# A change to a kernel

A Trainium2 kernel in Tile. Each change is traced through the code before it is run; then its result is given, and at the end why.

## The inputs

From the reference program:

~~~python
D_MODEL = 1024
BATCH = 1
SEQ = 2048
DEPTH = 1
CHUNK = 64
N_LEFT_CHUNKS = 8
A_HEADS = 8
A_HEAD_DIM = 64
A_WIDTH = A_HEADS * A_HEAD_DIM
REL_CLIP = 128
R_HEADS = 8
R_KEY_DIM = 64
R_VAL_DIM = 128
R_QK_WIDTH = R_HEADS * R_KEY_DIM
R_V_WIDTH = R_HEADS * R_VAL_DIM
ROPE_BASE = 10000.0
NORM_EPS = 1e-6
GN_EPS = 1e-5
NEG_INF = -1e30
IN_SPLITS = (A_WIDTH, A_WIDTH, A_WIDTH, A_WIDTH, R_QK_WIDTH, R_QK_WIDTH, R_V_WIDTH, R_V_WIDTH, D_MODEL, D_MODEL)
IN_WIDTH = 4 * A_WIDTH + 2 * R_QK_WIDTH + 2 * R_V_WIDTH + 2 * D_MODEL
kernel_name = "hybrid_chunk_attn_retention_gated"
_drawn_inputs = setup_inputs
def setup_inputs(seed: int = 0) -> dict:
    key = jax.random.key(seed)
    ks = jax.random.split(key, 10)
    x = jax.random.normal(ks[0], (BATCH, SEQ, D_MODEL), jnp.float32)
    norm_gain = 1.0 + 0.01 * jax.random.normal(ks[1], (DEPTH, D_MODEL), jnp.float32)
    w_in = jax.random.normal(ks[2], (DEPTH, D_MODEL, IN_WIDTH), jnp.float32) * D_MODEL ** -0.5
    rel_bias = 0.5 * jax.random.normal(ks[3], (DEPTH, A_HEADS, 2 * REL_CLIP + 1), jnp.float32)
    gn_gain = 1.0 + 0.01 * jax.random.normal(ks[4], (DEPTH, R_V_WIDTH), jnp.float32)
    w_out_attn = jax.random.normal(ks[5], (DEPTH, A_WIDTH, D_MODEL), jnp.float32) * A_WIDTH ** -0.5
    w_out_ret = jax.random.normal(ks[6], (DEPTH, R_V_WIDTH, D_MODEL), jnp.float32) * R_V_WIDTH ** -0.5
    w_out = jax.random.normal(ks[7], (DEPTH, D_MODEL, D_MODEL), jnp.float32) * D_MODEL ** -0.5
    final_gain = 1.0 + 0.01 * jax.random.normal(ks[8], (D_MODEL,), jnp.float32)
    return {"x": x, "norm_gain": norm_gain, "w_in": w_in, "rel_bias": rel_bias,
            "gn_gain": gn_gain, "w_out_attn": w_out_attn, "w_out_ret": w_out_ret,
            "w_out": w_out, "final_gain": final_gain}
def setup_inputs(seed=0):
    import zlib
    import numpy as np
    out = dict(_drawn_inputs(seed))
    spreads = {}
    factors = {'norm_gain': 7.951, 'rel_bias': 5.108, 'gn_gain': 8.0, 'final_gain': 5.996}
    for name, (base, spread) in spreads.items():
        noise = np.random.default_rng([zlib.crc32(name.encode()), seed]).standard_normal(out[name].shape)
        drawn = base * np.exp(spread * noise) if base else spread * noise
        out[name] = __import__('jax').numpy.asarray(drawn.astype(out[name].dtype))
    for name, factor in factors.items():
        out[name] = (out[name] * factor).astype(out[name].dtype)
    return out
~~~

## The kernel

This version passes the check below. Parts that the changes do not touch are left out, as marked.

~~~python
from collections import deque
from contextlib import ExitStack
import numpy as np
import concourse.bass as bass
import concourse.tile as tile
from concourse import mybir
from concourse._compat import with_exitstack
from concourse.masks import make_identity
F32 = mybir.dt.float32
F32R = mybir.dt.float32r
BF16 = mybir.dt.bfloat16
I32 = mybir.dt.int32
AF = mybir.ActivationFunctionType
ALU = mybir.AluOpType
AX = mybir.AxisListType
PSUM = bass.MemoryType.PSUM
DRAM = bass.MemoryType.DRAM
P = 128
SEQ = 2048
DM = 1024
CHUNK = 64
HEADS = 8
HD = 64
DV = 128
B = 512
NB = SEQ // B
T = 256
WIN = 640
ROPE_BASE = 10000.0
NORM_EPS = 1e-6
GN_EPS = 1e-5
MASK = 1e30
RSQRT_MAGIC = 1597463007.0
C_QA, C_KA, C_VA, C_GA = 0, 512, 1024, 1536
C_QR, C_KR, C_VR, C_GR = 2048, 2560, 3072, 4096
C_MA, C_MR = 5120, 6144
ORDERS = {"p": (0, 4, 1, 2, 3, 5, 6), "g": (0, 1, 2, 4, 3, 5, 6)}
FRONT = (0, 3, 5, 1, 2, 4, 6)
AHEAD = 3
PARTS = 8
RAWS = 3
SUMS = 3
LO_LAG = 4
CS = 6
E_PROJ = 23
E_ATT = 16
E_RET = 22
E_MRG = 23
PR_BUFS = 4
ATT_FILLS = (1.0, 1.0)
PV_LAG = 3
RET_FILLS = (2.1, 2.3)
ROT_LATE = 10
PUT = 6
RAW_LEADS = (9, 8)
TR_LATER = 16
YR_FROM = 14
YR_EVERY = 8
ONE = 31
@with_exitstack
def hybrid_kernel(
    ctx: ExitStack,
    tc: tile.TileContext,
    x: bass.AP,
    norm_gain: bass.AP,
    w_in: bass.AP,
    rel_rev: bass.AP,
    gn_gain: bass.AP,
    w_out_attn: bass.AP,
    w_out_ret: bass.AP,
    w_out: bass.AP,
    final_gain: bass.AP,
    rot_k: bass.AP,
    rot_q: bass.AP,
    dmask: bass.AP,
    kdecay: bass.AP,
    onehot: bass.AP,
    out: bass.AP,
):
    nc = tc.nc
    gammas = [1.0 - 2.0 ** (-5.0 - h) for h in range(HEADS)]
    const = ctx.enter_context(tc.tile_pool(name="const", bufs=1))
    res = ctx.enter_context(tc.tile_pool(name="res", bufs=1))
    wp = ctx.enter_context(tc.tile_pool(name="wp", bufs=1))
    small = ctx.enter_context(tc.tile_pool(name="small", bufs=4))
    ps_acc = ctx.enter_context(tc.tile_pool(name="ps_acc", bufs=4, space=PSUM))
    dram = ctx.enter_context(tc.tile_pool(name="dram", bufs=1, space=DRAM))
    phase = [None]
    epool, xpool = [None], [None]
    def r32(ap):
        return ap.bitcast(F32)
    def ACC(name):
        return ps_acc.tile([P, 512], F32, tag="acc", name=name)
    def C(name, dt=F32):
        return wp.tile([P, 512], dt, tag="c", bufs=CS, name=name)
    def E(name, dt=F32, shape=(P, 512)):
        return epool[0].tile(list(shape), dt, tag="e", name=name)
    def TR(name):
        return xpool[0].tile([P, 512], F32, tag="tr", name=name)
    def D(name, shape, dt=F32):
        return dram.tile(list(shape), dt, name=name)
    def open_phase(name, e_bufs, tr_bufs=0):
        st = ExitStack()
        phase[0] = st
        epool[0] = st.enter_context(tc.tile_pool(name=f"e_{name}", bufs=e_bufs, reuse_waits="tile"))
        if tr_bufs:
            xpool[0] = st.enter_context(
                tc.tile_pool(name=f"tr_{name}", bufs=tr_bufs, space=PSUM, reuse_waits="tile")
            )
        return st
    class Ordered:
        def __init__(self, engine):
            self.engine = engine
        def __getattr__(self, name):
            op = getattr(self.engine, name)
            def call(*a, **k):
                return tc.keep_in_program_order(op(*a, **k))
            return call
    strict = [True]
    class Sometimes(Ordered):
        def __getattr__(self, name):
            return super().__getattr__(name) if strict[0] else getattr(self.engine, name)
    pe, act, dve, pool = Ordered(nc.tensor), Sometimes(nc.scalar), Sometimes(nc.vector), Sometimes(nc.gpsimd)
    dma = Ordered(nc.sync).dma_start
    ident = const.tile([P, P], F32, name="ident")
    make_identity(nc, ident)
    gn = const.tile([P, HEADS], F32, name="gn")
    ng = const.tile([P, 8], F32, name="ng")
    NOH = 2 * ONE + 1
    ohr = const.tile([P, NOH], F32R, name="ohr")
    flip = const.tile([P, P], F32, name="flip")
    R = [
        [res.tile([P, 4, B], F32R, tag=f"r{m}{n}", name=f"r{m}{n}") for n in range(2)]
# ... lines 134 to 139 left out
    krscr = [[D(f"krs_{c}_{b}", [2, 2, 4, 32, 2, T], F32R) for b in range(NB)] for c in range(2)]
    qrscr = [[D(f"qrs_{c}_{b}", [2, 4, 32, 2, 2, T], F32R) for b in range(NB)] for c in range(2)]
    kdscr = [[D(f"kds_{p}_{b}", [P, 2, 2, T], F32R) for b in range(NB)] for p in range(4)]
    vrscr = [[D(f"vrs_{h}_{b}", [P, 4, 2, DV], F32R) for b in range(NB)] for h in range(HEADS)]
# ... lines 144 to 167 left out
        for _ in range(3):
# ... lines 169 to 171 left out
    def split(dst_h, dst_l, src, eng=None):
        act.copy(dst_h, src)
        (eng or dve).tensor_tensor(dst_l, src, r32(dst_h), ALU.subtract)
    PRODUCTS = [(0, "b11", "x"), (4, "t2", "y"), (5, "t3", "v"), (1, "b21", "x"),
                (3, "t1", "z"), (2, "t4", "w"), (6, "b22", "z")]
    def to_parts(m, k, t, eng=None):
        split(R[m][0][:, k, :], R[m][1][:, k, :], t, eng)
# ... lines 179 to 185 left out
    def later(n, fn):
        order[0] += 1
        deferred.append((steps[0] + n, order[0], fn))
        deferred.sort(key=lambda e: e[:2])
    def put(lag, dst, src):
        later(lag, lambda: dma(dst, src))
    def soon(n, fn):
        later(n, fn) if ahead[0] else fn()
    def flush():
        while deferred:
            deferred.pop(0)[2]()
    class Chunk:
        def __init__(self, job, c):
            self.job, self.c = job, c
            self.raw, self.parts, self.b = None, {}, None
            self.ps, self.started, self.done, self.got = {}, set(), set(), {}
        def load(self, js=None):
            self.raw = self.raw or []
            for j in range(self.job.kh) if js is None else js:
                raw = wp.tile([P, 4, T], F32, tag="raw", bufs=RAWS, name=f"raw_{self.job.name}_{self.c}_{j}")
                (dma if self.job.resident else act.dma_start)(raw, self.job.stream(self.c, j))
                self.raw.append(raw)
        def half(self, j, c):
            if self.job.paired[self.c]:
                return self.raw[j].rearrange("p k (i h c) -> p k h i c", i=4, h=2)[:, :, c]
            return self.raw[j][:, :, c * P:(c + 1) * P]
        def shaped(self, t):
            return t.rearrange("p k (i c) -> p k i c", i=4) if self.job.paired[self.c] else t
        def make(self, key, src, eng):
            name = f"{self.job.name}_{self.c}_{key}"
            ws = [wp.tile([P, 4, P], F32R, tag="p", bufs=PARTS, name=f"w{i}_{name}") for i in "hl"]
            wh, wl = (self.shaped(w) for w in ws)
            act.copy(wh, src)
            soon(LO_LAG if strict[0] else 0, lambda: eng.tensor_tensor(wl, src, r32(wh), ALU.subtract))
            self.parts[key] = ws
        def matmuls(self, o, ws, rs, start, stop):
            for k in range(4):
                mm = lambda a, b, first, last: pe.matmul(
                    o, a[:, k, :], b[:, k, :], start=first, stop=last, skip_group_check=True
                )
                mm(ws[0], rs[0], start and k == 0, False)
                mm(ws[0], rs[1], False, False)
                mm(ws[1], rs[0], False, stop and k == 3)
                if k < 3:
                    yield
        def bank(self, name):
            if name not in self.ps:
                self.ps[name] = ACC(f"ps_{self.job.name}_{self.c}_{name}")
            return self.ps[name]
    SUMS_OF = (("t1", "b12", "b11"), ("t2", "b22", "t1"), ("t3", "b12", "b22"), ("t4", "b21", "t2"))
    SUM_AT = {
# ... lines 237 to 240 left out
    class Strassen(Chunk):
        def sum(self, dst, one, two, ring=None):
            b = self.b
            if dst in b:
                return
            name = f"{dst}_{self.job.name}_{self.c}"
            t = wp.tile([P, 4, P], F32, tag="t", bufs=SUMS, name=name) if ring is None else \
                ring(name).rearrange("p (k c) -> p k c", k=4)
            b[dst] = self.shaped(t)
            pool.tensor_tensor(b[dst], b[one], b[two], ALU.subtract)
        def sums(self, n):
            if self.b is None:
                self.b = {f"b{j + 1}{c + 1}": self.half(j, c) for j in range(2) for c in range(2)}
            for s in SUMS_OF if self.c >= self.job.front else ():
                if s[0] in SUM_AT[self.job.orders[self.c] if strict[0] else "loose"].get(n, ()):
                    self.sum(*s)
        def prepare(self, n):
            self.sums(n)
            for s in SUMS_OF:
                if s[0] == PRODUCTS[n][1]:
                    self.sum(*s)
            late = pool if n in self.job.lo_pool or self.c < self.job.front and n == 6 else dve
            self.make(n, self.b[PRODUCTS[n][1]], late)
        def product(self, n):
# ... lines 265 to 273 left out
            if n == 0:
                self.u2 = C(f"u2_{name}")
                act.copy(self.u2, ps["x"])
            elif n == 1:
                dve.tensor_tensor(self.u2, ps["y"], self.u2, ALU.add)
# ... lines 279 to 293 left out
    class Plain(Chunk):
        def at(self, n):
            kh = self.job.kh
            return n // (2 * kh), n // kh % 2, n % kh
        def prepare(self, n):
            c, i, j = self.at(n)
            if i == 0:
                self.make((c, j), self.half(j, c), dve)
        def product(self, n):
            job = self.job
            c, i, j = self.at(n)
            ws = self.parts[c, j] if i == 0 else self.parts.pop((c, j))
            o = self.bank((c, i))
            yield from self.matmuls(o, ws, R[job.resident[i, j]], j == 0, j == job.kh - 1)
            if j == job.kh - 1:
                job.epilogue(self.c, i, c, o, self.got.pop((c, i)))
        def before(self, n):
            c, i, _ = self.at(n)
            self.got[c, i] = self.job.before(self.c, i, c)
# ... lines 313 to 332 left out
    def prime(n):
        while ready[0] < min(n, len(seq)):
            _, ch, k = seq[ready[0]]
            ch.prepare(k)
            ready[0] += 1
            if ahead[0] and strict[0] and ready[0] + 1 < len(seq):
                _, ch, k = seq[ready[0] + 1]
                if isinstance(ch, Strassen):
                    ch.sums(k)
    def dense(jobs):
# ... lines 343 to 346 left out
        for at, (job, ch, n) in enumerate(seq):
            if isinstance(ch, Strassen):
                begins.setdefault(ch, at)
        sooner = {at - lead: (ch, [j]) for ch, at in begins.items() for j, lead in enumerate(RAW_LEADS)}
        for at, (job, ch, n) in enumerate(seq):
# ... lines 352 to 366 left out
    def step():
        steps[0] += 1
        while deferred and deferred[0][0] <= steps[0]:
            deferred.pop(0)[2]()
        try:
            next(stream[0])
        except StopIteration:
            while deferred:
                deferred.pop(0)[2]()
            return False
        return True
    def fill(n):
        credit[0] += n
        while credit[0] >= 1.0 and steps[0] < limit[0] and step():
            credit[0] -= 1.0
        credit[0] = min(credit[0], 1.0)
    def run_to(n):
        while steps[0] < n and step():
            pass
    def deviation(ss, rs, y, tmp, v):
        dve.scalar_tensor_tensor(v, ss[:, :, 0], DM * NORM_EPS, ss[:, :, 1], ALU.add, ALU.add)
        dve.tensor_scalar(tmp.bitcast(I32), v.bitcast(I32), 1, None, ALU.logical_shift_right)
        dve.tensor_scalar(y.bitcast(I32), tmp.bitcast(I32), -1.0, RSQRT_MAGIC, ALU.mult, ALU.add)
        for n in range(3):
            dve.scalar_tensor_tensor(tmp, y, -0.5, v, ALU.mult, ALU.mult)
            dve.tensor_tensor(tmp, tmp, y, ALU.mult)
            dve.scalar_tensor_tensor(rs if n == 2 else y, tmp, 1.5, y, ALU.add, ALU.mult)
    def start_up():
# ... lines 395 to 399 left out
        raws = [wp.tile([P, 4, T], F32, tag="raw", bufs=RAWS, name=f"raw_f{n}") for n in range(3)]
# ... lines 401 to 406 left out
        def rows(xs, tok, t):
            for f in range(2):
                dma(xs[t][f], x[0, tok + t * P:tok + (t + 1) * P, 512 * f:512 * f + 512])
        def quarter(c, key):
            j, h = int(key[1]) - 1, int(key[2]) - 1
            dma(ch[c].b[key], w_cols(w_in, jobs[0].cols[c], 2, j)[:, :, h * P:(h + 1) * P])
        ss = {i: small.tile([P, 4, 2], F32, tag="ss", bufs=2, name=f"ss_{i}") for i in "ab"}
        nn = {i: [small.tile([P, 4], F32, tag=f"n{v}", bufs=2, name=f"n{v}_{i}") for v in range(4)] for i in "ab"}
        def squares(xs, i, t, on_dve=False):
            for f in range(2):
                junk = junks[on_dve].bitcast(BF16)[:, 512 * f:512 * f + 512]
                if on_dve:
                    dve.tensor_tensor_reduce(
                        junk, xs[t][f], xs[t][f], 1.0, 0.0, ALU.mult, ALU.add, ss[i][:, t, f:f + 1]
                    )
                else:
                    act.activation(junk, xs[t][f], AF.Square, accum_out=ss[i][:, t, f:f + 1])
        def chain(i, t0, t1):
            deviation(ss[i][:, t0:t1], *(n[:, t0:t1] for n in nn[i]))
        def scale(xs, i, t, f, on_act=False):
            r = nn[i][0][:, t:t + 1]
            if on_act:
                act.mul(xs[t][f], xs[t][f], r)
            else:
                dve.tensor_scalar(xs[t][f], xs[t][f], r, None, ALU.mult)
        def turn(ps, k, xs, f, ts=range(4)):
            for t in ts:
                pe.transpose(ps[:, t * P:(t + 1) * P], xs[t][f][:, k * P:(k + 1) * P], ident)
        def hi(m, k, ps, g):
            act.activation(R[m][0][:, k, :], ps, AF.Copy, scale=ng[:, g:g + 1])
        def lo(m, k, ps, g):
            dve.scalar_tensor_tensor(
                R[m][1][:, k, :], ps, ng[:, g:g + 1], r32(R[m][0][:, k, :]), ALU.mult, ALU.subtract
            )
# ... lines 441 to 507 left out
        def other(k):
            p21[k] = ACC(f"p21_{k}")
            turn(p21[k], k, xb, 0)
# ... lines 511 to 518 left out
        def combine(k):
            g, g2 = ng[:, k:k + 1], ng[:, 4 + k:5 + k]
            act.activation(a21[k], p21[k], AF.Copy, scale=g)
            dve.scalar_tensor_tensor(s3[k], p21[k], g, a11[k], ALU.mult, ALU.subtract)
            dve.scalar_tensor_tensor(s2[k], p22[k], g2, s3[k], ALU.mult, ALU.add)
# ... lines 524 to 565 left out
    def second_half(at):
        ss = small.tile([P, 8, 2], F32, tag="ss8", bufs=1, name="ss8")
        rs = small.tile([P, 8], F32, tag="rs8", bufs=1, name="rs8")
        def norm(t):
            xs = [E(f"xn_{t}_{f}") for f in range(2)]
            for f in range(2):
                dma(xs[f], x[0, 2 * B + t * P:2 * B + (t + 1) * P, 512 * f:512 * f + 512])
            def squares(f):
                act.activation(xs[f], xs[f], AF.Square, accum_out=ss[:, t, f:f + 1])
            for f in range(2):
                later(10 + 3 * f, lambda f=f: squares(f))
        def chain():
            tiny = TR("tiny")
            y = tiny[:, 0:8]
            tmp, v = (small.tile([P, 8], F32, tag=f"{n}8", bufs=1, name=f"{n}8") for n in "tv")
            deviation(ss, rs, y, tmp, v)
# ... lines 582 to 586 left out
            def fetch(i, f):
                a = tiles[i, f] = E(f"xs_{k}_{i}_{f}", shape=(P, 4, P))
                rows = x[0, (2 + i) * B:(3 + i) * B, 512 * f + k * P:512 * f + (k + 1) * P]
                dma(a, rows.rearrange("(t p) c -> p t c", p=P))
                later(8, lambda: scale(i, f))
            def scale(i, f):
                a = tiles[i, f]
                for t in range(4):
                    later(t // 2, lambda t=t: act.mul(a[:, t], a[:, t], rs[:, 4 * i + t:4 * i + t + 1]))
                later(6, lambda: turn(i, f))
            def turn(i, f):
                a = tiles[i, f]
                ps = TR(f"pst_{k}_{i}_{f}")
                for t in range(4):
                    pe.transpose(ps[:, t * P:(t + 1) * P], a[:, t, :], ident)
                a = tiles[i, f] = a.rearrange("p t c -> p (t c)")
                later(1, lambda: act.activation(a, ps, AF.Copy, scale=ng[:, 4 * f + k:4 * f + k + 1]))
            def store(m, t, lag):
                put(lag + 4, cscr[m][k], t)
            def first():
                s1 = tiles["s1"] = E(f"s1_{k}")
                pool.tensor_tensor(s1, tiles[1, 0], tiles[1, 1], ALU.add)
                store(2, tiles[1, 1], 2)
                store(3, s1, 4)
            def second():
                a11 = tiles[0, 0]
                s2 = tiles["s2"] = E(f"s2_{k}")
                dve.tensor_tensor(s2, tiles["s1"], a11, ALU.subtract)
                dve.tensor_tensor(tiles[1, 0], tiles[1, 0], a11, ALU.subtract)
                store(0, a11, 2)
                store(4, s2, 4)
                store(5, tiles[1, 0], 4)
            def third():
                a12 = tiles[0, 1]
                s4 = E(f"s4_{k}")
                pool.tensor_tensor(s4, a12, tiles["s2"], ALU.subtract)
                store(1, a12, 2)
                store(6, s4, 4)
# ... lines 625 to 633 left out
    def refill(m, k, src, lag, low=None):
        wh, wl = R[m][0][:, k, :], R[m][1][:, k, :]
        dma(r32(wl), src)
        later(lag, lambda: act.copy(wh, r32(wl)))
        later(lag + 2, lambda: (low or dve).tensor_tensor(wl, r32(wl), r32(wh), ALU.subtract))
    def reload(n):
        m, at = PRODUCTS[n][0], ORDERS["p"].index(n)
        for k in range(4):
            t = 4 * at + k
            later(1, lambda k=k, t=t: refill(m, k, cscr[m][k], 7 + 4 * t // 3 - 4 * at, pool if t % 3 == 2 else dve))
    def w_cols(w, col, n, j):
        rows = w.shape[1] // n
        return w[0, rows * j:rows * j + rows, col:col + T].rearrange("(k p) f -> p k f", p=P)
    def w_stream(w, cols, n=2):
        def stream(c, j):
            return w_cols(w, cols[c], n, j)
        return stream
    def turned(src, name):
        tr = TR(name)
        for t in range(4):
            pe.transpose(tr[:, t * P:(t + 1) * P], src[:, t * P:(t + 1) * P], ident)
        return tr
    def halves(t):
        return r32(t).rearrange("p (u n) -> p u n", u=2)
    def two(name, shape=(P, 512)):
        return [E(f"{n}_{name}", F32R, shape) for n in "hl"]
    def ep_qa(cc, b, j, src, ps):
        p = 2 * cc + j
        def go():
            qh, ql = two(f"qa_{b}_{p}")
            act.mul(qh, src, -0.125)
            def rest():
                dve.scalar_tensor_tensor(ql, src, -0.125, r32(qh), ALU.mult, ALU.subtract)
                put(PUT, r32(qascr[p][b][:, :, 0, :]), halves(qh))
                put(PUT, r32(qascr[p][b][:, :, 1, :]), halves(ql))
            soon(2, rest)
        go() if ps else soon(1, go)
    def ep_ka(cc, b, j, src, ps):
        p = 2 * cc + j
        def go():
            kh, kl = two(f"ka_{b}_{p}")
            act.copy(kh, src)
            def rest():
                dve.tensor_tensor(kl, src, r32(kh), ALU.subtract)
                for i in range(2):
                    put(PUT, r32(kascr[2 * p + i][b][0:64, :]), r32(kh[64 * i:64 * i + 64, :]))
                    put(PUT, r32(kascr[2 * p + i][b][64:128, :]), r32(kl[64 * i:64 * i + 64, :]))
            soon(2, rest)
        go() if ps else soon(1, go)
    def plain(src, ps, name):
        if not ps:
            return src
        t = E(name)
        act.copy(t, src)
        return t
    def ep_va(cc, b, j, src, ps):
        p = 2 * cc + j
        v = plain(src, ps, f"vat_{b}_{p}")
        def rest():
            tr = turned(v, f"trva_{b}_{p}")
            pv = tr.rearrange("p (t i d) -> p i t d", t=4, i=2)
            vt = [E(f"vat_{b}_{p}_{i}", F32R, (P, 4, P)) for i in range(2)]
            def high(i):
                act.copy(vt[i][:, :, 0:HD], pv[:, i])
            def low(i):
                dve.tensor_tensor(vt[i][:, :, HD:P], pv[:, i], r32(vt[i][:, :, 0:HD]), ALU.subtract)
                put(PUT, r32(vascr[2 * p + i][b]), r32(vt[i]).rearrange("p t c -> p (t c)"))
            for i in range(2):
                later(1 + i, lambda i=i: high(i))
                later(3 + i, lambda i=i: low(i))
        later(7, rest)
    tables = {}
    def load_tables(kind, cc, b):
        two_ = (rot_k[cc], kdecay[cc]) if kind == "k" else (rot_q[0, cc], rot_q[1, cc])
        tables[kind, cc, b] = [E(f"cs_{kind}_{cc}_{b}_{n}") for n in range(2)]
        for t, src in zip(tables[kind, cc, b], two_):
            dma(t, src[:, b * B:(b + 1) * B])
# ... lines 711 to 722 left out
            def cross(n):
                dve.tensor_tensor(ts[n], xs[1 - n], s, ALU.mult)
            def own(n):
                dve.tensor_tensor(xs[n], xs[n], c, ALU.mult)
            def both(n):
                dve.tensor_tensor(xs[n], xs[n], ts[n], ALU.add if n else ALU.subtract)
# ... lines 729 to 735 left out
    def parted(xs, nm, at, eng, dst):
        ws = {}
        def high(n):
            ws[n] = two(f"{nm}_{n}")
            act.copy(ws[n][0], xs[n])
        def low(n):
            eng.tensor_tensor(ws[n][1], xs[n], r32(ws[n][0]), ALU.subtract)
            for i in range(2):
                put(PUT, dst(i, n), halves(ws[n][i]))
        for n in range(2):
            later(at + n, lambda n=n: high(n))
            later(at + 4 + 2 * n, lambda n=n: low(n))
    def queries(cc, b, xs, nm, late):
        parted(xs, nm, late + 9, dve, lambda i, h: r32(qrscr[cc][b][:, :, :, h, i]).rearrange("u i c t -> (i c) u t"))
    def keys(cc, b, xs, nm, late):
        parted(xs, nm, late + 9, pool, lambda i, h: r32(krscr[cc][b][:, i, :, :, h]).rearrange("u i c t -> (i c) u t"))
        def turn(u):
# ... lines 753 to 759 left out
            def high(n):
                kt.append(E(f"kdt_{nm}_{u}_{n}", F32R, (P, 2, 2, P)))
                act.copy(kt[n][:, :, :, 0:HD], pk[:, 2 * n:2 * n + 2])
            def low(n):
                dve.tensor_tensor(
                    kt[n][:, :, :, HD:P], pk[:, 2 * n:2 * n + 2], r32(kt[n][:, :, :, 0:HD]), ALU.subtract
                )
                put(PUT, r32(kdscr[2 * cc + n][b][:, u]), r32(kt[n]).rearrange("p i t c -> p i (t c)"))
# ... lines 768 to 772 left out
    def ep_vr(cc, b, j, src, ps):
# ... lines 774 to 776 left out
        def rest():
            tr = turned(v, f"trvr_{nm}")
            pv = tr.rearrange("p (t d) -> p t d", t=4)
            sm = small.tile([P, 4], F32, tag="vsum", name=f"vsum_{nm}")
            vc = v.rearrange("p (t d) -> p t d", t=4)
            vv = []
            def centred():
                dve.tensor_reduce(sm, pv, AX.X, ALU.add)
                dve.scalar_tensor_tensor(
                    vc, sm.unsqueeze(2).broadcast_to([P, 4, DV]), -1.0 / DV, pv, ALU.mult, ALU.add,
                )
            def high():
                vv.extend(two(f"vr_{nm}", (P, 4, DV)))
                act.copy(vv[0], vc)
            def low():
                pool.tensor_tensor(vv[1], vc, r32(vv[0]), ALU.subtract)
                for n in range(2):
                    put(PUT, r32(vrscr[h][b][:, :, n, :]), r32(vv[n]))
# ... lines 795 to 799 left out
        def epilogue(cc, b, j, src, ps):
            nm = f"g_{steps[0]}_{b}_{cc}_{j}"
            g = C(nm) if ps or silu else src
            def squashed():
                act.activation(g, src, AF.Tanh, scale=0.5)
                if silu:
                    soon(1, lambda: dve.scalar_tensor_tensor(g, g, 1.0, src, ALU.add, ALU.mult))
            if ps:
                squashed()
            else:
                soon(1, squashed)
            put(8, dst[2 * cc + j][b], g)
# ... lines 812 to 814 left out
        def epilogue(c, i, j, src, ps):
            kinds[c][1](kinds[c][2], 2 * s + i, j, src, ps)
        for c, (col, _, cc) in enumerate(kinds):
# ... lines 818 to 825 left out
    QA, KA, VA, KR, QR, VR = (
# ... lines 827 to 830 left out
    QKV = [QA[0], KA[0], KR[0], VA[0], VR[0], QR[0], KA[1], VR[1], KR[1], QA[1], VR[2], QR[1], VA[1], VR[3]]
    GATES = [(C_GA, ep_gate(uascr, True), cc) for cc in range(2)]
# ... lines 833 to 835 left out
    def fill_ya(s, i, m):
        for k in range(4):
            later(1 + k, lambda k=k: refill(m, k, oascr[k][2 * s + i], 8))
    def finish_yr(h, b, lead):
        a, u, r = (E(f"{n}_{h}_{b}") for n in ("yr", "yv", "rb"))
        dma(a, orscr[h // 2][b][h % 2])
        dma(u, urscr[h][b])
        dma(r, rsscr[b // 2][8 * b + h].rearrange("(o d) -> o d", o=1).broadcast_to([P, B]))
        def gated():
            dve.scalar_tensor_tensor(a, a, gn[:, h:h + 1], u, ALU.mult, ALU.mult)
        def rest():
            pool.tensor_tensor(a, a, r, ALU.mult)
            put(6, yrscr[h][b], a)
        later(lead, gated)
        later(lead + 2, rest)
    def fill_yr(s, i, j, m):
        for k in range(4):
            later(1 + 2 * k, lambda k=k: refill(m, k, yrscr[4 * j + k][2 * s + i], 10))
    def before_ba(s):
        def load(c, i, j):
            d, b = 2 * c + j, 2 * s + i
            g = C(f"ga_{d}_{b}")
            dma(g, mascr[d][b])
            return g
        return load
    def ep_ba(s):
        def epilogue(c, i, j, ps, g):
            dve.scalar_tensor_tensor(g, g, 1.0, ps, ALU.add, ALU.mult)
            put(4, tascr[2 * c + j][2 * s + i], g)
        return epilogue
    def before_br(s):
        def load(c, i, j):
            d, b = 2 * c + j, 2 * s + i
            g, ta = C(f"gr_{d}_{b}"), C(f"ta_{d}_{b}")
            dma(g, mrscr[d][b])
            dma(ta, tascr[d][b])
            return g, ta
        return load
    def ep_br(s):
        def epilogue(c, i, j, ps, got):
            g, ta = got
            dve.scalar_tensor_tensor(g, g, 1.0, ps, ALU.add, ALU.mult)
            pool.tensor_tensor(g, g, ta, ALU.add)
            put(7, mxscr[2 * s + i][2 * c + j], g)
        return epilogue
    def fill_wo(i, j, m):
        def fetch(k):
            a = E(f"wo_{i}_{j}_{k}")
            row = (4 * j + k) * P
            dma(a, w_out[0, row:row + P, 512 * i:512 * i + 512])
            later(10, lambda: act.copy(R[m][0][:, k, :], a))
            later(12, lambda: dve.tensor_tensor(R[m][1][:, k, :], a, r32(R[m][0][:, k, :]), ALU.subtract))
        for k in range(4):
            later(1 + 2 * k, lambda k=k: fetch(k))
    def mx_stream(c, j):
        b, u = c // 2, c % 2
        return mxscr[b][4 * j:4 * j + 4, :, T * u:T * u + T].rearrange("k p t -> p k t")
    rows_out = {}
    def before_out(c, i, j):
        t = 2 * c + j
        xr, fg = E(f"xr_{t}_{i}"), E(f"fg_{t}_{i}")
        dma(xr, x[0, t * P:(t + 1) * P, 512 * i:512 * i + 512])
        dma(
            fg, final_gain[512 * i:512 * i + 512].rearrange("(o d) -> o d", o=1).broadcast_to([P, 512]),
        )
        return xr, fg
    def ep_out(c, i, j, src, got):
# ... lines 903 to 905 left out
        if t not in rows_out:
            rows_out[t] = ({}, small.tile([P, 2], F32, tag="fs", bufs=4, name=f"fs_{t}"))
# ... lines 908 to 913 left out
        ft, fr, tm, hv = (small.tile([P, 1], F32, tag=f"f{n}", bufs=2, name=f"f{n}_{t}") for n in range(4))
# ... lines 915 to 921 left out
    def attention(s, sbp, ps_wide):
        ATT_FILL = ATT_FILLS[s]
        wide = ps_wide.tile([P, 1536], F32, tag="wide", name="wide")
        po = ps_wide.tile([P, 512], F32, tag="po", name="po")
        kts, vts, qts, bts, uts, oas, prs = {}, {}, {}, {}, {}, {}, {}
        units = [(h, b, un) for h in range(HEADS) for b in (2 * s, 2 * s + 1) for un in range(2)]
        def load_k(h, b):
            kts[h, b] = E(f"ka_{h}_{b}", F32R)
            dma(r32(kts[h, b]), r32(kascr[h][b]))
        def load_v(h, b):
            vts[h, b] = E(f"va_{h}_{b}", F32R, (P, 4, P))
            dma(r32(vts[h, b]).rearrange("p t c -> p (t c)"), r32(vascr[h][b]))
        def load_q(h, b, un):
            q = E(f"qa_{h}_{b}_{un}", F32R, (P, 2, T))
            rows = qascr[h // 2][b][64 * (h % 2):64 * (h % 2) + 64, un]
            for half in range(2):
                dma(r32(q[64 * half:64 * half + 64]), r32(rows))
            qts[h, b, un] = q
        def load_u(h, b):
            uts[h, b] = E(f"ua_{h}_{b}")[0:64]
            dma(uts[h, b], uascr[h // 2][b][64 * (h % 2):64 * (h % 2) + 64])
        def load_bias(h):
            row = escr[h]
            bt = sbp.tile([P, WIN], F32, tag="bt", bufs=2, name=f"bt_{h}")
            dma(bt, bass.AP(tensor=row.tensor, offset=row.offset, ap=[[1, P], [1, WIN]]))
            bts[h] = bt
        def turn_bias(h):
            bt = bts[h]
            ps = ACC(f"psb_{h}")[:, 0:256]
            pe.matmul(ps, flip, bt[:, 384:640], start=True, stop=True)
            def rest():
                act.copy(bt[:, 384:640], ps)
                pool.memset(bt[0:64, WIN - 64:WIN], MASK)
                pool.memset(bt[64:128, 0:64], MASK)
            later(1, rest)
        def soft(h, b, un, a):
            t = 2 * un + a
            nm = f"{h}_{b}_{t}"
            if b > 0:
# ... lines 961 to 968 left out
            sp = wide[:, s0:s0 + w]
            q = qts[h, b, un]
            for part in range(2):
                for j0, j1, k, k0 in parts:
# ... lines 973 to 976 left out
            pr = sbp.tile([P, WIN], F32, tag="pr", bufs=PR_BUFS, name=f"pr_{nm}")
            mn = small.tile([P, 1], F32, tag="mn", name=f"mn_{nm}")
            rsum = small.tile([P, 1], F32, tag="rsum", name=f"rsum_{nm}")
            bt = bts[h]
            def least():
                dve.tensor_tensor_reduce(
                    pr[:, 0:w], sp, bt[:, WIN - w:WIN], 1.0, 3.0e38, ALU.add, ALU.min, mn,
                )
            def exps():
                act.activation(pr[:, 0:w], pr[:, 0:w], AF.Exp, bias=mn, scale=-1.0, accum_out=rsum)
            def normed():
                dve.reciprocal(rsum, rsum)
                pool.tensor_scalar(pr[:, 0:w], pr[:, 0:w], rsum, 1.0, ALU.mult, ALU.mult)
# ... lines 990 to 992 left out
            return pr
        def weighted(h, b, un, pr2):
            nk = 6 if b > 0 else 2 * un + 2
            lo = [0, 1] if b > 0 else [0, 0]
            hi = [nk - 1, nk]
            o = po[:, un * 256:(un + 1) * 256]
            for gr in range(nk // 2):
                js = [2 * gr + 1, 2 * gr] if gr in (0, nk // 2 - 1) else [2 * gr, 2 * gr + 1]
                tp = ACC(f"tp_{h}_{b}_{un}_{gr}")
                ok, none, parts = [], [], []
                for n, j in enumerate(js):
                    for a in range(2):
                        c = (2 * n + a) * P
                        if lo[a] <= j < hi[a]:
                            pe.transpose(
                                tp[:, c:c + P], pr2[a][:, (j - lo[a]) * P:(j - lo[a] + 1) * P], ident
                            )
                            ok.append(c)
                        else:
                            none.append(c)
                c0, c1 = ok[0], ok[-1] + P
                assert c1 - c0 == len(ok) * P
                def part(which, gr=gr, tp=tp, none=none, parts=parts, c0=c0, c1=c1):
                    t = E(f"pt{which}_{h}_{b}_{un}_{gr}", F32R)
                    parts.append(t)
                    for c in none:
                        dve.memset(r32(t[:, c:c + P]), 0.0)
                    if which == "h":
                        act.copy(t[:, c0:c1], tp[:, c0:c1])
                    else:
                        dve.tensor_tensor(t[:, c0:c1], tp[:, c0:c1], r32(parts[0][:, c0:c1]), ALU.subtract)
                def product(gr=gr, js=js, parts=parts):
                    for n, j in enumerate(js):
                        k = 2 * un + j if b > 0 else j + 4
                        v4 = vts[h, b - 1 + k // 4][:, k % 4, :]
                        for i, t in enumerate(parts):
                            pe.matmul(
                                o, v4, t[:, 256 * n:256 * n + 256],
                                start=(gr == 0 and n == 0 and i == 0),
                                stop=(gr == nk // 2 - 1 and n == 1 and i == 1),
                            )
                    if gr == nk // 2 - 1:
                        later(1, out_)
                part("h")
                later(1, lambda part=part: part("l"))
                later(PV_LAG, product)
                yield
            def out_():
                if un == 0:
                    return
                oa, u = E(f"oa_{h}_{b}")[0:64], uts[h, b]
                act.copy(oa, po[64:128])
                later(1, lambda: dve.tensor_tensor(oa, po[0:64], oa, ALU.add))
                later(3, lambda: pool.tensor_tensor(oa, oa, u, ALU.mult))
                put(6, oascr[h // 2][b][64 * (h % 2):64 * (h % 2) + 64], oa)
        load_bias(0)
        if s:
            load_k(0, 1)
        load_k(0, 2 * s)
        load_q(0, 2 * s, 0)
        fill(12)
        turn_bias(0)
        fill(6)
        for m in range(len(units) + 1):
            if m < len(units):
                h, b, un = units[m]
                if m + 1 < len(units):
                    h2, b2, un2 = units[m + 1]
                    load_q(h2, b2, un2)
                    if un2 == 0:
                        if s and b2 == 2:
                            load_k(h2, 1)
                        load_k(h2, b2)
                if un == 0:
                    if s and b == 2:
                        load_v(h, 1)
                    load_v(h, b)
                else:
                    load_u(h, b)
                if (b, un) == (2 * s, 0) and h + 1 < HEADS:
                    load_bias(h + 1)
                if (b, un) == (2 * s + 1, 0) and h + 1 < HEADS:
                    turn_bias(h + 1)
                prs[m] = [soft(h, b, un, 0)]
                fill(2 * ATT_FILL)
                prs[m].append(soft(h, b, un, 1))
                fill(ATT_FILL)
            if m:
                for _ in weighted(*units[m - 1], prs.pop(m - 1)):
                    fill(ATT_FILL)
        fill(PV_LAG + 2)
    def retention(s, ps_ret):
        RET_FILL = RET_FILLS[s]
        ssq = ps_ret.tile([32, 512], F32, tag="ssq", bufs=1, name="ssq")
        state = epool[0].tile([HD, 2, DV], F32, tag="state", bufs=1, name="state")
        sstks = {}
        todo = [(p, st) for p in range(4) for st in range(4 * s, 4 * s + 4)]
        tiles, values, dms = {}, {}, {}
        begun = [False]
        def load_scored(p, st):
            if st == 4 * s:
                load_masks(p)
            b, un = st // 2, st % 2
            nm = f"{p}_{st}"
            cc = p // 2
            ks = E(f"kr_{nm}", F32R, (P, 2, T))
            qs = []
            for n in range(2):
                dma(
                    r32(ks[64 * n:64 * n + 64]),
                    r32(krscr[cc][b][un, n, 2 * (p % 2):2 * (p % 2) + 2]).rearrange("i c h t -> (c h) i t"),
                )
            for i in range(2):
                q = E(f"qr_{nm}_{i}", F32R, (P, 2, T))
                for half in range(2):
                    dma(
                        r32(q[64 * half:64 * half + 64]),
                        r32(qrscr[cc][b][un, 2 * (p % 2) + i]).rearrange("c h n t -> (c h) n t"),
                    )
                qs.append(q)
            tiles[p, st] = ks, qs
        def load_valued(p, st):
            b, un = st // 2, st % 2
            nm = f"{p}_{st}"
            kd = E(f"kd_{nm}", F32R, (P, 2, T))
            dma(r32(kd), r32(kdscr[p][b][:, un]))
            vs = []
            for i in range(2):
                v = E(f"vr_{nm}_{i}", F32R, (P, 2, 2 * DV))
                dma(
                    r32(v), r32(vrscr[2 * p + i][b][:, 2 * un:2 * un + 2]).rearrange("p t n d -> p t (n d)")
                )
                vs.append(v)
            values[p, st] = vs, kd.rearrange("p i (t c) -> p i t c", t=2)
            if st == 4:
                dma(state.rearrange("p i c -> p (i c)"), stscr[p])
                sstk = epool[0].tile([P, 2, DV], F32R, tag="sstk", bufs=2, name=f"sstk_{p}_{st}")
                dma(r32(sstk).rearrange("p i c -> p (i c)"), r32(skscr[p]))
                sstks[p, 4] = sstk
        def load_masks(p):
            dms[p] = [E(f"dm_{p}_{i}") for i in range(2)]
            for i in range(2):
                dma(dms[p][i], dmask[2 * p + i])
        def scores(p, st, i):
            nm = f"{p}_{st}_{i}"
            ks, qs = tiles[p, st]
            sp = ps_ret.tile([P, 512], F32, tag="sr", bufs=2, name=f"sr_{nm}")
            for kk in range(2):
                o = sp[:, kk * T:(kk + 1) * T]
                kcol = ks[:, i, kk * P:(kk + 1) * P]
                pe.matmul(o, kcol, qs[i][:, 0, :], start=True, stop=False)
                pe.matmul(o, kcol, qs[i][:, 1, :], start=False, stop=True)
            got = []
            def masked():
                sm = E(f"sm_{nm}")
                dve.tensor_tensor(sm, sp, dms[p][i], ALU.mult)
                later(2, lambda: high(sm))
            def high(sm):
                got.append(E(f"sh_{nm}", F32R))
                act.copy(got[0], sm)
                later(2, lambda: low(sm))
            def low(sm):
                got.append(E(f"sl_{nm}", F32R))
                pool.tensor_tensor(got[1], sm, r32(got[0]), ALU.subtract)
            later(1, masked)
            return got
        def update(p, st):
            vs, kd = values[p, st]
            kv = ACC(f"kv_{p}_{st}")
            for i in range(2):
                for kk in range(2):
                    pe.matmul(
                        kv[:, i * 256:(i + 1) * 256], kd[:, i, kk, :], vs[i][:, kk, :],
                        start=(kk == 0), stop=(kk == 1),
                    )
            kvv = kv.rearrange("p (i c) -> p i c", i=2)
            def added():
                for i in range(2):
                    if st == 0:
                        act.copy(state[:, i, :], kvv[0:64, i, 0:DV])
                        continue
                    dve.scalar_tensor_tensor(
                        state[:, i, :], state[:, i, :], float(gammas[2 * p + i] ** T), kvv[0:64, i, 0:DV],
                        ALU.mult, ALU.add,
                    )
                dve.tensor_tensor(state, kvv[0:64, :, DV:2 * DV], state, ALU.add)
                dve.tensor_tensor(state, kvv[64:128, :, 0:DV], state, ALU.add)
                dve.tensor_tensor(state, kvv[64:128, :, DV:2 * DV], state, ALU.add)
                sstk = epool[0].tile([P, 2, DV], F32R, tag="sstk", bufs=2, name=f"sstk_{p}_{st}")
                sstks[p, st + 1] = sstk
                later(3, lambda: high(sstk))
            def high(sstk):
                act.copy(sstk[0:64], state)
                later(1, lambda: low(sstk))
            def low(sstk):
                dve.tensor_tensor(sstk[64:128], state, r32(sstk[0:64]), ALU.subtract)
                if st == 3:
                    put(3, stscr[p], state.rearrange("p i c -> p (i c)"))
                    put(3, r32(skscr[p]), r32(sstk).rearrange("p i c -> p (i c)"))
            later(1, added)
        def sure(here):
            while not here():
                deferred.pop(0)[2]()
# ... lines 1196 to 1202 left out
                pe.matmul(o, sstk[:, i, :], qs[i][:, 0, :], start=True, stop=False)
                pe.matmul(o, sstk[:, i, :], qs[i][:, 1, :], start=False, stop=False)
            for kk in range(2):
                v4 = vs[i][:, kk, :]
                c = slice(kk * T, (kk + 1) * T)
                pe.matmul(o, v4[:, 0:DV], sh[:, c], start=(st == 0 and kk == 0), stop=False)
                pe.matmul(o, v4[:, 0:DV], sl[:, c], start=False, stop=False)
                pe.matmul(o, v4[:, DV:2 * DV], sh[:, c], start=False, stop=(kk == 1))
        def evacuate(p, st, ops):
            b, un = st // 2, st % 2
            nm = f"{p}_{st}"
            got = []
            def out_():
                oz = E(f"oz_{nm}")
                o2 = E(f"o2_{nm}")
                act.copy(oz, ops)
                act.activation(o2, ops, AF.Square)
                put(
                    2,
                    orscr[p][b][:, :, un * T:(un + 1) * T].rearrange("i p t -> p i t"),
                    oz.rearrange("p (i t) -> p i t", i=2),
                )
                later(2, lambda: high(o2))
            def high(o2):
                got.append(E(f"o2h_{nm}", F32R))
                act.copy(got[0], o2)
                later(2, lambda: low(o2))
            def low(o2):
                got.append(E(f"o2l_{nm}", F32R))
                pool.tensor_tensor(got[1], o2, r32(got[0]), ALU.subtract)
            later(1, out_)
            def sums():
                sure(lambda: len(got) == 2)
                for i in range(2):
                    r = 8 * b + 2 * p + i
                    for n, t in enumerate(got):
                        pe.matmul(
                            ssq[:, un * T:(un + 1) * T], ohr[:, ONE - r:ONE - r + 32],
                            t[:, i * T:(i + 1) * T],
                            start=not begun[0], stop=(p == 3 and st == 4 * s + 3 and i == 1 and n == 1),
                            skip_group_check=True,
                        )
                        begun[0] = True
            return sums
        load_scored(*todo[0])
        load_valued(*todo[0])
        load_scored(*todo[1])
        pend = None
        items = [(p, st, i) for p, st in todo for i in range(2)]
        fill(10)
        parts = {items[0]: scores(*items[0])}
        fill(RET_FILL)
        parts[items[1]] = scores(*items[1])
        fill(RET_FILL * 2)
        for n, (p, st, i) in enumerate(items):
            m = n // 2
            if i == 0:
                ops = ps_ret.tile([P, 512], F32, tag="o", bufs=1, name=f"o_{p}_{st}")
                if st < 7:
                    update(p, st)
                if m + 1 < len(todo):
                    load_valued(*todo[m + 1])
            fill(RET_FILL)
            if i == 1 and pend:
                pend()
            output(p, st, i, parts.pop((p, st, i)), ops)
            if i == 1:
                pend = evacuate(p, st, ops)
            if n + 2 < len(items):
                parts[items[n + 2]] = scores(*items[n + 2])
            if i == 0 and m + 2 < len(todo):
                load_scored(*todo[m + 2])
            fill(RET_FILL)
        fill(9)
        pend()
        y, tmp, hv, var = (E(f"rt{n}")[0:32] for n in range(4))
        chain = [
            lambda: dve.tensor_scalar(var, ssq, 1.0 / DV, GN_EPS, ALU.mult, ALU.add),
            lambda: dve.tensor_scalar(tmp.bitcast(I32), var.bitcast(I32), 1, None, ALU.logical_shift_right),
            lambda: dve.tensor_scalar(y.bitcast(I32), tmp.bitcast(I32), -1.0, RSQRT_MAGIC, ALU.mult, ALU.add),
        ]
        for _ in range(3):
            chain += [
                lambda: dve.scalar_tensor_tensor(tmp, y, -0.5, var, ALU.mult, ALU.mult),
                lambda: dve.tensor_tensor(tmp, tmp, y, ALU.mult),
                lambda: dve.scalar_tensor_tensor(y, tmp, 1.5, y, ALU.add, ALU.mult),
            ]
        chain.append(lambda: dma(rsscr[s], y))
        for n, fn in enumerate(chain):
            later(1 + n, fn)
        fill(len(chain))
    st = open_phase("proj0", E_PROJ, 4)
    jobs = [
        projection("p0", 0, QKV, front=2),
        projection("g0", 0, GATES, (2, 5)),
        projection("p1", 1, QKV),
        projection("g1", 1, GATES, (2, 5)),
    ]
    RYA = {(0, 0): 0, (1, 0): 4}
    RYR = {(0, 0): 5, (0, 1): 1, (1, 0): 3, (1, 1): 2}
    RWO = {(0, 0): 6, (0, 1): 0, (1, 0): 4, (1, 1): 5}
    for s in range(2):
        jobs.append(Job(f"ba{s}", 4, w_stream(w_out_attn, [T * c for c in range(4)], 1), ep_ba(s),
                        kh=1, resident=RYA, before=before_ba(s)))
        jobs.append(Job(f"br{s}", 4, w_stream(w_out_ret, [T * c for c in range(4)]), ep_br(s),
                        resident=RYR, before=before_br(s)))
    jobs.append(Job("out", 8, mx_stream, ep_out, resident=RWO, before=before_out))
    end, at = {}, 0
    for j in jobs:
        at += j.size
        end[j.name] = at
    def hook(name, c, n, fn):
        hooks.setdefault((name, c, n), []).append(fn)
    for n in range(7):
        hook("g0", 13, n, lambda n=n: reload(n))
# ... lines 1318 to 1341 left out
        def rest():
            dve.tensor_copy(ohr, oh)
            dve.tensor_scalar(ext, ext, -1.0, None, ALU.mult)
            dve.tensor_copy(held, ext[:, 0:1].broadcast_to([HEADS, 511]))
            put(3, escr[:, 511:768], ext)
            put(3, escr[:, 0:511], held)
# ... lines 1348 to 1350 left out
    def heads(s):
        st = open_phase(f"att{s}", E_ATT)
        with tc.tile_pool(name=f"sbp{s}", bufs=1, reuse_waits="tile") as sbp:
            with tc.tile_pool(name=f"ps_wide{s}", bufs=1, space=PSUM, reuse_waits="tile") as ps_wide:
                attention(s, sbp, ps_wide)
                flush()
        st.close()
        st = open_phase(f"ret{s}", E_RET)
        with tc.tile_pool(name=f"ps_ret{s}", bufs=1, space=PSUM, reuse_waits="tile") as ps_ret:
            retention(s, ps_ret)
            flush()
        return st
# ... lines 1363 to 1366 left out
    st = heads(0)
# ... lines 1368 to 1370 left out
    st = open_phase("proj1", E_PROJ, 4)
# ... lines 1372 to 1377 left out
    st = heads(1)
# ... lines 1379 to 1381 left out
    st = open_phase("mrg", E_MRG, 4)
# ... lines 1383 to 1387 left out
def _constants():
    half = HD // 2
    inv = np.power(np.float32(ROPE_BASE), -np.arange(half, dtype=np.float32) / np.float32(half))
    ang = (np.arange(SEQ, dtype=np.float32)[:, None] * inv.astype(np.float32)[None, :]).astype(np.float64)
    cos, sin = np.cos(ang).T, np.sin(ang).T
# ... lines 1393 to 1396 left out
    cos, sin = np.tile(cos, (4, 1)), np.tile(sin, (4, 1))
    gq, gk = (np.repeat(g.reshape(2, 4, 1, SEQ), half, axis=2).reshape(2, P, SEQ) for g in (gq, gk))
    rot_q = np.stack([cos * gq, sin * gq]).astype(np.float32)
    j, q = np.arange(T)[:, None], np.arange(T)[None, :]
# ... lines 1401 to 1410 left out
    return {
        "rot_k": (cos * gk).astype(np.float32),
        "rot_q": rot_q,
        "dmask": dm.astype(np.float32),
        "kdecay": (sin * gk).astype(np.float32),
        "onehot": oh,
    }
_INS = ["x", "norm_gain", "w_in", "rel_rev", "gn_gain", "w_out_attn", "w_out_ret", "w_out",
        "final_gain", "rot_k", "rot_q", "dmask", "kdecay", "onehot"]
def kernel(**inputs):
    import concourse.bacc as bacc
# ... lines 1422 to 1427 left out
    for name in _INS:
        a = np.ascontiguousarray(given[name])
        arrays[f"in_{name}_dram"] = a
        args.append(
            nc.dram_tensor(f"in_{name}_dram", a.shape, mybir.dt.from_np(a.dtype), kind="ExternalInput").ap()
        )
    args.append(nc.dram_tensor("out_0_dram", (1, SEQ, DM), F32, kind="ExternalOutput").ap())
# ... lines 1435 to 1439 left out
~~~

## The check

Each version is built for the chip and then run in the instruction-level simulator with its race detector on. The run must end, and the outputs must be finite and agree with the reference within bounds. A version can fail by a data race, a semaphore race, a deadlock, NaN or inf, wrong values, a read of memory that it has not written, or a refusal by the build. The simulator fills memory that was never written with NaN and refuses most reads of bytes that still belong to an earlier tile. Tile gives a tile its slot at its first write; tiles of one tag take their slots in the order in which the code first writes them, while other ready work may be reordered; a deadlock over slots is found when the kernel is built.

## Change 1, to the kernel above

~~~diff
--- before.py
+++ after.py
@@ -49,7 +49,8 @@
 PR_BUFS = 4
 ATT_FILLS = (1.0, 1.0)
 PV_LAG = 3
-RET_FILLS = (2.1, 2.3)
+Q_LAG = 9
+RET_FILLS = (1.9, 2.2)
 ROT_LATE = 10
 PUT = 6
 RAW_LEADS = (9, 8)
@@ -1080,7 +1081,7 @@
             if m:
                 for _ in weighted(*units[m - 1], prs.pop(m - 1)):
                     fill(ATT_FILL)
-        fill(PV_LAG + 2)
+        fill(PV_LAG + 9)
     def retention(s, ps_ret):
         RET_FILL = RET_FILLS[s]
         ssq = ps_ret.tile([32, 512], F32, tag="ssq", bufs=1, name="ssq")
@@ -1090,8 +1091,6 @@
         tiles, values, dms = {}, {}, {}
         begun = [False]
         def load_scored(p, st):
-            if st == 4 * s:
-                load_masks(p)
             b, un = st // 2, st % 2
             nm = f"{p}_{st}"
             cc = p // 2
@@ -1104,12 +1103,11 @@
                 )
             for i in range(2):
                 q = E(f"qr_{nm}_{i}", F32R, (P, 2, T))
-                for half in range(2):
-                    dma(
-                        r32(q[64 * half:64 * half + 64]),
-                        r32(qrscr[cc][b][un, 2 * (p % 2) + i]).rearrange("c h n t -> (c h) n t"),
-                    )
+                dma(r32(q[0:64]), r32(qrscr[cc][b][un, 2 * (p % 2) + i]).rearrange("c h n t -> (c h) n t"))
+                later(Q_LAG + i, lambda q=q: act.copy(q[64:128], r32(q[0:64])))
                 qs.append(q)
+                if st == 4 * s:
+                    load_mask(p, i)
             tiles[p, st] = ks, qs
         def load_valued(p, st):
             b, un = st // 2, st % 2
@@ -1124,15 +1122,15 @@
                 )
                 vs.append(v)
             values[p, st] = vs, kd.rearrange("p i (t c) -> p i t c", t=2)
+        def load_state(p, st):
             if st == 4:
                 dma(state.rearrange("p i c -> p (i c)"), stscr[p])
                 sstk = epool[0].tile([P, 2, DV], F32R, tag="sstk", bufs=2, name=f"sstk_{p}_{st}")
                 dma(r32(sstk).rearrange("p i c -> p (i c)"), r32(skscr[p]))
                 sstks[p, 4] = sstk
-        def load_masks(p):
-            dms[p] = [E(f"dm_{p}_{i}") for i in range(2)]
-            for i in range(2):
-                dma(dms[p][i], dmask[2 * p + i])
+        def load_mask(p, i):
+            dms.setdefault(p, []).append(E(f"dm_{p}_{i}"))
+            dma(dms[p][i], dmask[2 * p + i])
         def scores(p, st, i):
             nm = f"{p}_{st}_{i}"
             ks, qs = tiles[p, st]
@@ -1247,9 +1245,10 @@
         load_scored(*todo[0])
         load_valued(*todo[0])
         load_scored(*todo[1])
+        load_state(*todo[0])
         pend = None
         items = [(p, st, i) for p, st in todo for i in range(2)]
-        fill(10)
+        fill(13)
         parts = {items[0]: scores(*items[0])}
         fill(RET_FILL)
         parts[items[1]] = scores(*items[1])
@@ -1262,6 +1261,7 @@
                     update(p, st)
                 if m + 1 < len(todo):
                     load_valued(*todo[m + 1])
+                    load_state(*todo[m + 1])
             fill(RET_FILL)
             if i == 1 and pend:
                 pend()
~~~

### Trace

1. The hunks, in the diff's order.
   - Constants: `Q_LAG = 9` is new. `RET_FILLS` goes from (2.1, 2.3) to (1.9, 2.2).
   - Tail of `attention`: `fill(PV_LAG + 2)` becomes `fill(PV_LAG + 9)`, so 5 becomes 12.
   - `load_scored`: the `load_masks` call at its top goes. Each q tile (tag "e", `[128, 2, 256]`, F32R) is now filled by one DMA into partitions 0 to 63. A deferred `act.copy` at lag `Q_LAG + i` fills 64 to 127. `load_mask(p, i)` follows each q when `st == 4 * s`.
   - `load_valued`: the `st == 4` part moves to `load_state` (tags "state" and "sstk").
   - `load_masks` becomes `load_mask`, one tile at a time.
   - Prologue: `load_state(*todo[0])` comes after the loads, and `fill(10)` becomes `fill(13)`.
   - Loop: `load_state(*todo[m + 1])` follows `load_valued`.

2. Legality of the new copy. `act.copy(q[64:128], r32(q[0:64]))` reads and writes SBUF on ScalarE, starting at partitions 0 and 64. The free shape is `[2, 256]` on both sides and the output is F32R. The source values were already split into F32R parts by `two(...)` and `parted`, so copying them to F32R again should keep them. A shift by 64 partitions in one ScalarE instruction appears also in `act.copy(oa, po[64:128])`. The operands suit the engine; what remains is the order.

3. The attention tail. `fill(12)` only runs more steps of the filler stream, and `flush()` follows in `heads`. The stream's content is partly left out (`dense`), but no buffer of `attention` gains a reader from it.

4. Masks. `dms.setdefault(p, []).append(E(...))`, then `dma(dms[p][i], ...)`. For `st == 4 * s` the two loop trips give `dms[p][0]` and `dms[p][1]`, both before `scores(p, 4*s, i)` calls `masked`. The first-write order in tag "e" becomes ks, q0, dm0, q1, dm1, and all of these are DMAs issued in that order. The next request's three tiles and the value tiles follow. The prologue holds 5 + 3 + 3 = 11 of `E_RET = 22` slots. This closes.

5. State. For s = 1, `load_state(0, 4)` runs before the loop, and later p's run at n = 2m with `todo[m + 1]` having st = 4. At that point the item in hand has st = 7, and `if st < 7` makes no update, so no update is pending on `state` from that item. The preceding update (st = 6) was traced at n − 2; its `added` at lag 1, `high` 3 steps after and `low` 1 after that take 5 steps. Four fills of 2.2 give at least 8, so they are traced before the DMA. This closes.

6. Prologue timing of the q copies. `load_scored(todo[0])` and `load_scored(todo[1])` run at one step count S, so the copies are due at S + 9 and S + 10. `fill(13)` adds 13 to `credit` and runs about 13 steps, if `limit` (its setting is left out) allows. `step()` runs every deferred entry due at or before `steps[0]`. Both tiles of both requests are therefore complete before `scores(*items[0])`.

7. Steady-state timing: does the copy for the third request come before the matmuls that read it? The loop body's order is: `fill(RET_FILL)`; `pend()` when i == 1; `output`; `scores(*items[n + 2])`; then `if i == 0 and m + 2 < len(todo): load_scored(*todo[m + 2])`; `fill(RET_FILL)`.
   - n = 0, m = 0: `scores(items[2])`, then `load_scored(todo[2])` at step count L. Copy of q0 is due at L + 9, copy of q1 at L + 10. Then fill number 1.
   - n = 1: fill 2, `pend` is None, output, `scores(items[3])`, fill 3.
   - n = 2: fill 4, output, `scores(items[4])`, which is (0, 2, 0) for s = 0, that is `todo[2]`, i = 0.
   Four fills lie between. With `RET_FILLS[0] = 1.9` that is 7.6 credits plus a carried fraction below 1 (steps subtract 1.0 while credit is at least 1.0), so at most 8 steps. If `limit` binds there are fewer.

8. At `scores(0, 2, 0)`, `steps[0]` is at most L + 8. The entry due at L + 9 has not run, because `deferred[0][0] <= steps[0]` is false for it. `scores` itself calls no `sure`; its matmuls are `pe.matmul(o, kcol, qs[i][:, 0, :], ...)` and `pe.matmul(o, kcol, qs[i][:, 1, :], ...)`, over all 128 partitions of q0. They are traced before the copy that writes partitions 64 to 127.

9. Can something else run the copy early? `sure` pops deferred entries in due order until its condition holds. Lines 1196 to 1202, the head of `output`, are left out and may call it. The entries that a `sure` there would likely wait for are the `masked`, `high`, `low` chain of `scores` (lags 1, 2, 2) and that of `update` (1, 3, 1). For n = 2 both chains were begun at n = 0, at or before L, so they end by L + 5, sooner than the copy at L + 9. A pop for them does not reach it. At n = 1 `pend` is None, so `sums` pops nothing.

10. A middle trip and the last. At n = 2m, `load_scored(todo[m + 2])` again has four fills before `scores` of its i = 0 item at n = 2m + 2, so 7 or 8 steps for s = 0 against 9. The last load is at m = 13, n = 26, read at n = 28, with the same count. For i = 1 there are six fills, 11.4 credits, at least 11 steps against a lag of 10, so q1 is in time. For s = 1, 8.8 credits give 8 or 9 steps, so q0 is late on some trips. The removed second DMA of `for half in range(2)` was traced inside `load_scored`, so it had no such gap.

11. What the machine reads. Tile orders accesses as they are traced; a matmul traced before the copy gets no wait on it, and the copy waits for the matmul instead. Partitions 64 to 127 of that q0 slot have no write under this tile. The slot holds nothing, or an earlier "e" tile's bytes. The tile itself was first written by the DMA, so its slot exists and no slot cycle follows from this.

12. Weighing. The masks, state and prologue close. The q0 copy is traced too late by at least one step for every request from `todo[2]` on in the first retention, independent of engine scheduling. The expected first failure is the read of partitions 64 to 127 of q0 by the score matmuls at (p, st, i) = (0, 2, 0), as unwritten or stale memory. NaN or wrong numbers would only be later consequences.

Verdict before the run: it reads memory that it has not written, or goes out of bounds (chance of passing: 4 in 100).

### Result

The version read memory that it had not written, or went out of bounds.

~~~text
RuntimeError: Attempt to read data for sbuf tensor qr_0_2_0_7162 (id: 1327) accessed memory that's potentially conflicting with
  - pth_7_1_1_2_6876 (line 98, id: 1274)
~~~

## Trying a fix

Step 8 found this: the matmuls of scores(0, 2, 0) are traced before the q0 copy due at L + 9. The message names that tile, qr_0_2_0; its upper half still conflicts with pth_7_1_1_2 of attention. Every copy must precede its matmuls, including where limit stops the fills.

~~~diff
--- before.py
+++ after.py
@@ -50,5 +50,5 @@
 ATT_FILLS = (1.0, 1.0)
 PV_LAG = 3
-Q_LAG = 9
+Q_LAG = 6
 RET_FILLS = (1.9, 2.2)
 ROT_LATE = 10
@@ -1091,4 +1091,5 @@
         tiles, values, dms = {}, {}, {}
         begun = [False]
+        copied = set()
         def load_scored(p, st):
             b, un = st // 2, st % 2
@@ -1105,5 +1106,8 @@
                 q = E(f"qr_{nm}_{i}", F32R, (P, 2, T))
                 dma(r32(q[0:64]), r32(qrscr[cc][b][un, 2 * (p % 2) + i]).rearrange("c h n t -> (c h) n t"))
-                later(Q_LAG + i, lambda q=q: act.copy(q[64:128], r32(q[0:64])))
+                def twin(i=i, q=q):
+                    act.copy(q[64:128], r32(q[0:64]))
+                    copied.add((p, st, i))
+                later(Q_LAG + i, twin)
                 qs.append(q)
                 if st == 4 * s:
@@ -1135,4 +1139,5 @@
             nm = f"{p}_{st}_{i}"
             ks, qs = tiles[p, st]
+            sure(lambda: (p, st, i) in copied)
             sp = ps_ret.tile([P, 512], F32, tag="sr", bufs=2, name=f"sr_{nm}")
             for kk in range(2):
~~~

Four fills of 1.9 give at least 7 steps, so copies due after 6 and 7 steps are traced before their scores; sure covers a stopped stream. The copy sits earlier in ScalarE order and waits for its DMA. About 20 live "e" tiles at that load fit E_RET = 22, so a slot cycle seems unlikely. The left-out filler work in the second retention, which may use the same tag, is the main remaining risk. Chance of passing: 83 in 100.

The patched version passed the check.

The run confirms that copies due after 6 and 7 steps, with `sure` in `scores` behind them, meet the check; nothing was run on a chip. The patch cures the fault and keeps the single DMA per q tile. It gives up three steps of lag. That the filler may stop, or shares the tag, was a guess at left-out lines. Neither the lag nor `sure` was tested alone.

## Why change 1 failed

Tile takes its dependencies from the order in which accesses are traced, so a write has to be traced before the read that needs it. A read traced first gets no wait for that write; the write waits for the read instead. The order itself comes from the code: a count of steps decided when the deferred copy was traced.

Before the change, both DMAs of `for half in range(2):` were traced inside `load_scored`, ahead of any reader whatever the fills ran.

A chip would likely be harmed (not run): the low-part rows of `ks` would multiply leftover attention data, giving wrong scores.

The trace in hindsight. The forecast before the change's run was right. Steps 7 and 8 decided it, and they hold. Step 9 touched the left-out head of `output`, but argued from the printed chains, and the result agrees. Step 11 left open whether the slot was empty or held an old tile: it held attention's. The mask, state and fill changes that steps 3 to 5 closed also stand in the patched version, which passed. Step 10's lateness at 2.2 was not seen in a run.

To carry over. When a write that a reader needs is deferred, it must be traced before that reader. Either count the fewest steps that the fills between its request and its first reader can run, with no carry, and compare with the lag for the earliest reader on a steady trip as well as in the prologue; or force the deferred entry before the read, as `sure` does, where the count may fall short.
